# A change to a kernel

A Trainium2 kernel in raw Bass. Each change is traced through the code before it is run; then its result is given, and at the end why.

## The inputs

From the reference program:

~~~python
D_MODEL = 1024
BATCH = 1
SEQ = 512
DEPTH = 2
N_MEM = 256
A_HEADS = 8
A_HEAD_DIM = 64
A_WIDTH = A_HEADS * A_HEAD_DIM
KV_RANK = 128
IDX_HEADS = 8
IDX_DIM = 32
TOPK_MAX = 256
Q_BLOCK = 128
POOL_WINDOWS = (2, 4, 8, 16)
N_POOL_GROUPS = 4
POOL_GROUP = 64
POOL_WIDTH = N_POOL_GROUPS * POOL_GROUP
C_HEADS = 4
C_HEAD_DIM = 64
C_WIDTH = C_HEADS * C_HEAD_DIM
N_BRANCH = 3
REL_BUCKETS = 32
REL_MAX_DIST = 128
D_FF = 2816
EPS = 1e-6
NEG = -1e30
IN_SPLITS = (A_WIDTH, KV_RANK, IDX_HEADS * IDX_DIM, IDX_DIM, IDX_HEADS,
             POOL_WIDTH, C_WIDTH, N_BRANCH * D_MODEL)
IN_WIDTH = sum(IN_SPLITS)
kernel_name = "hybrid_dsa_pool_memattn_macaron"
_drawn_inputs = setup_inputs
def setup_inputs(seed: int = 0) -> dict:
    key = jax.random.key(seed)
    ks = jax.random.split(key, 24)
    f32 = jnp.float32
    L = DEPTH
    def nrm(k, shape, fan_in):
        return jax.random.normal(k, shape, f32) * fan_in ** -0.5
    def gain(k, shape):
        return 1.0 + 0.05 * jax.random.normal(k, shape, f32)
    return {
        "x": jax.random.normal(ks[0], (BATCH, SEQ, D_MODEL), f32),
        "mem": jax.random.normal(ks[1], (BATCH, N_MEM, D_MODEL), f32),
        "rel_bias": 0.5 * jax.random.normal(ks[2], (REL_BUCKETS, A_HEADS), f32),
        "ffn1_norm": gain(ks[3], (L, D_MODEL)),
        "ffn1_w_in": nrm(ks[4], (L, D_MODEL, 2 * D_FF), D_MODEL),
        "ffn1_w_out": nrm(ks[5], (L, D_FF, D_MODEL), D_FF),
        "mix_norm": gain(ks[6], (L, D_MODEL)),
        "w_in": nrm(ks[7], (L, D_MODEL, IN_WIDTH), D_MODEL),
        "kv_norm": gain(ks[8], (L, KV_RANK)),
        "w_uk": nrm(ks[9], (L, KV_RANK, A_HEADS, A_HEAD_DIM), KV_RANK),
        "w_uv": nrm(ks[10], (L, KV_RANK, A_HEADS, A_HEAD_DIM), KV_RANK),
        "w_pool": nrm(ks[11], (L, N_POOL_GROUPS, POOL_GROUP, POOL_GROUP), POOL_GROUP),
        "pool_scale": gain(ks[12], (L, POOL_WIDTH)),
        "mem_norm": gain(ks[13], (L, D_MODEL)),
        "w_mem_kv": nrm(ks[14], (L, D_MODEL, 2 * C_WIDTH), D_MODEL),
        "w_branch_a": nrm(ks[15], (L, A_WIDTH, D_MODEL), A_WIDTH),
        "w_branch_b": nrm(ks[16], (L, POOL_WIDTH, D_MODEL), POOL_WIDTH),
        "w_branch_c": nrm(ks[17], (L, C_WIDTH, D_MODEL), C_WIDTH),
        "w_out": nrm(ks[18], (L, D_MODEL, D_MODEL), D_MODEL),
        "ffn2_norm": gain(ks[19], (L, D_MODEL)),
        "ffn2_w_in": nrm(ks[20], (L, D_MODEL, 2 * D_FF), D_MODEL),
        "ffn2_w_out": nrm(ks[21], (L, D_FF, D_MODEL), D_FF),
        "final_norm": gain(ks[22], (D_MODEL,)),
    }
def setup_inputs(seed=0):
    import zlib
    import numpy as np
    out = dict(_drawn_inputs(seed))
    spreads = {}
    factors = {'kv_norm': 4.947, 'mem_norm': 8.0}
    for name, (base, spread) in spreads.items():
        noise = np.random.default_rng([zlib.crc32(name.encode()), seed]).standard_normal(out[name].shape)
        drawn = base * np.exp(spread * noise) if base else spread * noise
        out[name] = __import__('jax').numpy.asarray(drawn.astype(out[name].dtype))
    for name, factor in factors.items():
        out[name] = (out[name] * factor).astype(out[name].dtype)
    return out
~~~

## The kernel

This version passes the check below. Parts that the changes do not touch are left out, as marked.

~~~python
import math
from collections import namedtuple
from contextlib import ExitStack
import numpy as np
import concourse.bass as bass
from concourse import mybir
F32 = mybir.dt.float32
F32R = mybir.dt.float32r
ALU = mybir.AluOpType
ACT = mybir.ActivationFunctionType
AX = mybir.AxisListType
P = 128
D = 1024
T = 512
L = 2
M = 256
KD = D // P
# ... lines 18 to 21 left out
IH = 8
ID = 32
# ... lines 24 to 35 left out
RAW_SLOTS, SPLIT_SLOTS, BANKS = 2, 4, 4
TH = T // 2
GROUPS = {"A": (0, 8), "B": (8, 8), "C": (16, 6)}
COUPLES = (0, 4, 1, 5, 2, 6, 3, 7)
N_OUT = GROUPS["C"][1]
# ... lines 41 to 82 left out
assert UNITS % SPLIT_SLOTS == 0 and CHUNKS % BANKS == 0
G_MIX, G_FFN2, G_NEXT, G_MEM, G_KV, G_POOL = 0, 8, 16, 24, 32, 33
W_POOL, W_UK, W_UV, N_PAR = 35, 163, 675, 1187
K_ID, K_ONE, K_CAUSAL, K_COUNT, K_GAIN, N_CONST = 0, 128, 256, 384, 416, 424
N_SCORES = 3 * IH
NBIAS = 384
N_WARM = 2
LOW_LAG = 2
SCALED_TWICE = (6, 7)
FIRST_PIECES = 4
# ... lines 93 to 98 stand in the diff
    for qb in range(QB):
        a = [("A", qb, h) for h in range(H)]
        if late:
            a.insert(3, late)
        if qb + 1 < QB:
# ... lines 104 to 201 left out
        rows = slice(64 * (g % 2), 64 * (g % 2) + 64)
# ... lines 203 to 208 left out
def trunk(nc, xT, memT, wA, wO, wC, wM, wR, par, const, hot, out, bias_once, bias_rows):
    ctx = ExitStack()
    with ctx:
        def sb(name, shape, dt=F32, scope=ctx):
            return scope.enter_context(nc.sbuf_tensor(name, shape, dt))
        def sem(name):
            return ctx.enter_context(nc.semaphore(name))
# ... lines 216 to 233 left out
        rms = sb("rms", [P, T])
        ssq = sb("ssq", [P, T])
        ta = sb("ta", [P, T])
        over_d = sb("over_d", [P, P], F32R)
# ... lines 238 to 262 left out
            gate_a = sb("gate_a", [P, KD, T], F32, mix)
# ... lines 264 to 343 left out
        def rounds_to(g, name):
            return 5 * g + ("A11", "A12", "S3", "S2", "S1").index(name) + 1
        def pool_lows_to(g, name):
            return 4 * g + ("A11", "A12", "S3", "S1").index(name) + 1
# ... lines 348 to 357 left out
        def last_k(l, f):
            return ffn_at(l, f) * N_K + N_K - 1
        def hidden_row(p):
            if p.group == "C":
                hi, lo, n = (earlyH, earlyL, p.at) if p.at < 2 else (far4H, far4L, p.at - 2)
                return hi[:, n, :], lo[:, n, :]
            if p.at < 4:
                return near4H[:, p.at, :], near4L[:, p.at, :]
            return far4H[:, p.at - 4, :], far4L[:, p.at - 4, :]
        def made_in(p):
            return obank if p.kind == "S" else bank[2]
        def summed(f_at, p):
            return 3 * k_couple_at(f_at, p) + (3 if p.at >= 4 else 1)
        u_first, c_first = (0, U_FFN2), (0, C_FFN2)
        def masks(qb):
            return causal if qb == 0 else picks[qb][:, :]
        def gain(at, k):
            return pr[:, bass.ds(at + k, 1)]
        bank = [ctx.enter_context(nc.psum_tensor(f"bank{i}", [P, 512], F32)) for i in range(BANKS - 2)]
        banks_two = ctx.enter_context(nc.psum_tensor("banks_two", [P, 2, 512], F32))
        bank += [banks_two[:, i, :] for i in range(2)]
        sbank = [ctx.enter_context(nc.psum_tensor(f"sbank{i}", [P, 512], F32)) for i in range(2)]
        tbank = ctx.enter_context(nc.psum_tensor("tbank", [P, 512], F32))
        obank = ctx.enter_context(nc.psum_tensor("obank", [P, 512], F32))
# ... lines 382 to 396 left out
        evacuated = sem("evacuated")
# ... lines 398 to 405 left out
        late_low = sem("late_low")
# ... lines 407 to 430 left out
        h_added = sem("h_added")
        u_high = sem("u_high")
        squared = sem("squared")
        u_ready = sem("u_ready")
        ssq_added = sem("ssq_added")
# ... lines 436 to 438 left out
        norm_mean = sem("norm_mean")
        norm_root = sem("norm_root")
        norm_taken = sem("norm_taken")
# ... lines 442 to 487 left out
        gate_exp = sem("gate_exp")
        gate_ready = sem("gate_ready")
        merged_sum = sem("merged_sum")
        merged_high = sem("merged_high")
# ... lines 492 to 497 stand in the diff
            return l * UNITS + (u + 1 + SPLIT_SLOTS)
        def chunk_at(l, c):
            return l * CHUNKS + (c + 1 + BANKS)
        def slot_used(eng, l, f, p, name):
# ... lines 502 to 506 left out
            else:
                before = g - 2 if name == "S3" else g - 1
                eng.wait_ge(product_done, 7 * before + PRODUCTS.index(name) + 1)
# ... lines 510 to 529 left out
        def _(sp):
            def load_half(l, s, half):
                ready = head_landed[s] if half == 0 else raw_landed[s]
                cols = slice(half * 4 * P, half * 4 * P + 4 * P)
                sp.dma_start(raw[:, s, cols], wA[bass.ds(l * 88 + s, 1), :, cols].rearrange("a p n -> p (a n)")
                             ).then_inc(ready, 16)
            def first_units(l, s0, s1):
                for s in range(s0, s1):
                    sp.wait_ge(split_done, l * UNITS + (s + 1))
# ... lines 539 to 551 left out
            def layer(l):
# ... lines 553 to 571 left out
                def load_seven(f, p, src):
                    g = k_at(l, f, p)
                    for q in ("A11", "A12", "A21", "A22"):
                        s, half = int(q[1]) - 1, int(q[2]) - 1
# ... lines 576 to 589 left out
                def ffn_units(f):
                    unit = u_first[f]
                    for p in FLOW:
                        if p.kind == "S":
                            for s in range(2):
                                if p.unit + s < RAW_SLOTS and f == 0:
                                    continue
                                sp.wait_ge(split_done, l * UNITS + unit + p.unit + s + 1)
                                sp.dma_start(raw[:, s, :], wA[l * 88 + 44 * f + 2 * p.at + s, :, :]
                                             ).then_inc(raw_landed[s], 16)
                        elif p.kind == "K":
                            if f == 0 and (p.group, p.at) == ("C", 4):
                                sp.wait_ge(product_done, 7 * k_at(l, f, pair_of("O", "B", 3)) + 7)
                                sp.dma_start(mem[:, :, :], memT).then_inc(mem_loaded, 16)
                            n = l * 88 + 44 * f + 2 * (GROUPS[p.group][0] + p.at)
                            load_seven(f, p, lambda s: wA[n + s, :, :])
                        else:
                            if f == 0 and (p.group, p.at) == ("A", 0):
                                sp.wait_ge(token_ready, 4 * ffn_at(l, f) + 4)
                                sp.dma_start(pr[:, :], par[l, :, :]).then_inc(par_loaded, 16)
# ... lines 610 to 613 left out
                    for q in ("A11", "A12", "A21", "A22"):
                        quarters_free(q, last_k(l, f))
                    units(wC, 16, KD * f, KD, N_OUT * P, unit + OUT_UNIT)
                ffn_units(0)
                units(wM, 48, 0, 24, 1024, U_MEM)
                with sp.Fori(0, 2) as j:
                    for i in range(12):
                        f, kind = i // 3, i % 3
                        s = (U_GBC + i) % RAW_SLOTS
                        sp.wait_ge(split_done, l * UNITS + j * 12 + (U_GBC + i + 1))
# ... lines 624 to 627 left out
                        sp.dma_start(raw[:, s, 0:1024 if kind < 2 else 512],
                                     src.rearrange("a p n -> p (a n)")).then_inc(raw_landed[s], 16)
                units(wR, 16, KD, KD, 512, U_BA)
                units(wM, 48, 40, KD, 1024, U_WO)
                ffn_units(1)
            for l in range(L):
# ... lines 634 to 644 stand in the diff
                pool.sem_inc(split_done, 1)
            def split(l, group, unit, w, cols):
                slot = w % RAW_SLOTS
                pool.wait_ge(raw_landed[slot], (l * (UNITS // RAW_SLOTS) + group) * 16 + 16)
                apart(pool, (unit_used, unit + 1))
                pool.tensor_scalar(wH[:, w, 0:cols], raw[:, slot, 0:cols], 1.0, 0.0, ALU.mult, ALU.add
                                   ).then_inc(rounded, 1)
                pool.wait_ge(rounded, unit + 1)
                pool.tensor_tensor(wL[:, w, 0:cols], raw[:, slot, 0:cols], wH[:, w, 0:cols].bitcast(F32),
                                   ALU.subtract).then_inc(split_done, 1)
            def split_piece(l, nth, s, half):
                unit, slot = l * UNITS + s, s % RAW_SLOTS
                landed = (l * (UNITS // RAW_SLOTS) + s // RAW_SLOTS) * 16 + 16
                if half == 0:
# ... lines 659 to 665 left out
                cols = slice(half * 4 * P, half * 4 * P + 4 * P)
                pool.tensor_scalar(wH[:, s, cols], raw[:, slot, cols], 1.0, 0.0, ALU.mult, ALU.add
                                   ).then_inc(piece_high, 1)
                pool.wait_ge(piece_high, l * (2 * FIRST_PIECES) + (nth + 1))
                low = pool.tensor_tensor(wL[:, s, cols], raw[:, slot, cols], wH[:, s, cols].bitcast(F32),
                                         ALU.subtract)
                low.then_inc(first_piece if half == 0 else split_done, 1)
                if half == 1:
                    pool.sem_inc(rounded, 1)
            for l in range(L):
# ... lines 676 to 703 left out
                def couple_sums(f, p):
                    n, j = 3 * s_couple_at(ffn_at(l, f), p), p.at % 4
                    left, right = slice(0, TH), slice(TH, T)
# ... lines 707 to 739 left out
                def ffn_units(f):
# ... lines 741 to 743 left out
                    for p in FLOW:
                        if p.kind == "S":
                            for u in (p.unit, p.unit + 1):
                                if f == 0 and u < FIRST_PIECES:
                                    continue
# ... lines 749 to 755 left out
                        if before is not None and second_of(before):
                            (couple_sums if before.kind == "S" else couple_lows)(f, before)
                        if before is not None and before.kind == "O" and f == 0:
                            add_mem(before)
                    first = u_first[f] + OUT_UNIT
                    for s in range(SPLIT_SLOTS):
                        pool.wait_ge(product_done, slots_left(last_k(l, f), s))
                        split(l, (first + s) // RAW_SLOTS, l * UNITS + first + s, s, N_OUT * P)
                    units(first, KD, N_OUT * P, skip=1)
                ffn_units(0)
                units(U_MEM, 24, 1024)
                with pool.Fori(0, 2) as j:
                    for i in range(12):
                        split(l, j * (12 // RAW_SLOTS) + (U_GBC + i) // RAW_SLOTS, l * UNITS + j * 12 + (U_GBC + i),
                              (U_GBC + i) % SPLIT_SLOTS, 1024 if i % 3 < 2 else 512)
# ... lines 771 to 779 stand in the diff
                pe.sem_inc(unit_used, 1)
            pe.sem_inc(norm_taken, 1)
            def take_unit(unit):
                pe.wait_ge(split_done, unit + 1 + RAW_SLOTS)
            def free_bank(chunk):
                pe.wait_ge(evacuated, chunk + 1)
            def exact(dst, w, tiles, hi, lo, first=True, last=True, before=None, within=None):
                for i, (t, k) in enumerate(tiles):
# ... lines 788 to 790 left out
                    pe.matmul(dst, a, hi[:, k, :], start=first and i == 0, stop=False)
                    pe.matmul(dst, b, hi[:, k, :], start=False, stop=False)
                    mm = pe.matmul(dst, a, lo[:, k, :], start=False, stop=last and i == len(tiles) - 1)
                    if within and i in within:
                        within[i]()
                return mm
            def mean_square(weights, src, n, cols=T, dst=obank):
                pe.wait_ge(norm_taken, n)
                pe.matmul(dst[:, 0:cols], weights, src[:, 0:cols], start=True, stop=True).then_inc(norm_mean, 1)
            def mean_of_halves(n_split, n):
                pe.wait_ge(norm_taken, n)
                pe.wait_ge(ssq_low, n_split)
                pe.matmul(obank[:, :], over_d[:, :], ssqH[:, :], start=True, stop=False)
                pe.matmul(obank[:, :], over_d[:, :], ssqL[:, :], start=False, stop=True).then_inc(norm_mean, 1)
            def rows_later(dst, w, ready, high, low):
# ... lines 806 to 811 left out
                for k in range(KD):
                    low(k)
                    mm = pe.matmul(dst, wH[:, w, k * P:(k + 1) * P], u0L[:, k, :], start=False, stop=k == KD - 1)
# ... lines 815 to 819 left out
            pe.matmul(tbank[0:H, 0:NBIAS], rel_sb, hot_sb, start=True, stop=True).then_inc(bias_full, 1)
            def launch_units():
# ... lines 822 to 832 left out
                for half in range(2):
                    rows = range(4 * half, 4 * half + 4)
                    for u in range(2):
# ... lines 836 to 840 left out
                        for n in range(4 + lag):
                            if n < 4:
                                high(u, rows[n])
                            if n >= lag:
                                mm = low(u, rows[n - lag])
                        if half == 1:
                            mm.then_inc(unit_used, 1)
            for l in range(L):
                def ffn(f, u_from, ssq_count, norm_n):
# ... lines 850 to 859 left out
                    def standard(p):
# ... lines 861 to 867 left out
                        for i in range(2):
# ... lines 869 to 872 left out
                            def weights(k):
# ... lines 874 to 888 left out
                    def product(dst, g, name, token, begin=False, end=False):
                        n = weights_at(name, g)
                        for k in range(4):
                            cols = slice((4 * n + k) * P, (4 * n + k) * P + P)
                            a, b = wH_flat[:, cols], wL_flat[:, cols]
                            hi, lo = token(k)
                            pe.matmul(dst, a, hi, start=begin and k == 0, stop=False)
                            pe.matmul(dst, b, hi, start=False, stop=False)
                            mm = pe.matmul(dst, a, lo, start=False, stop=end and k == 3)
                        mm.then_inc(product_done, 1)
                    def row(p, k, second):
                        cols = slice(TH * second, TH * second + TH)
# ... lines 901 to 905 left out
                    def sum_of(p, j, n):
                        at = {1: 0, 4: 1, 2: 2, 3: 3}[n]
                        cols = slice(TH * (at % 2), TH * (at % 2) + TH)
# ... lines 909 to 914 left out
                    def seven_products(p):
# ... lines 916 to 936 left out
                            pe.wait_ge(couple_sum, summed(ffn_at(l, f), before))
                        pe.wait_ge(late_low, 2 * g + 1)
                        product(bank[2][:, low], g, "A22", lambda k: sum_of(p, k, 4), begin=True)
                        pe.wait_ge(late_low, 2 * g + 2)
# ... lines 941 to 947 stand in the diff
                                    pe.wait_ge(pair_done, k_at(l, f, p) + 1)
# ... lines 949 to 959 stand in the diff
                            take_unit(u + i)
                            if i < 2:
                                rows(i, range(N_OUT - 1))
                            else:
                                rows(i, range(N_OUT)).then_inc(unit_used, 1)
# ... lines 965 to 970 stand in the diff
                        else:
                            seven_products(p)
                    if f == 0:
                        pe.wait_ge(mem_ssq, l * KD + KD)
                        pe.wait_ge(late_low, 2 * last_k(l, f) + 2)
                        mean_square(over_d[:, :].bitcast(F32), mem_rms, l * 5 + 2, M, tbank)
                    outs()
                ffn(0, 0, 8, 1)
                for i in range(4):
                    take_unit(l * UNITS + (U_MEM + i))
                    if i < 3:
                        free_bank(l * CHUNKS + (C_MEM + i))
                    w = (U_MEM + i) % SPLIT_SLOTS
                    if i < 2:
                        for k in range(KD):
# ... lines 986 to 989 left out
                            mm = pe.matmul(bank[i][:, 0:M], a, mem_lo[:, k, :], start=False, stop=k == KD - 1)
                    else:
                        if i == 2:
                            free_bank(l * CHUNKS + (C_MEM + 3))
                        for mb in range(2):
                            rows = slice(mb * P, (mb + 1) * P)
                            for t in range(4):
# ... lines 997 to 1001 left out
                                mm = pe.matmul(dst, mem_lo[:, k, rows], a, start=False, stop=k == KD - 1)
                    mm.then_inc(unit_used, 1)
# ... lines 1004 to 1032 left out
                def logits(i):
# ... lines 1034 to 1045 left out
                    if kind == "C":
                        if i == 0:
                            pe.wait_ge(evacuated, chunk_at(l, C_IN + 5))
                        for j in range(2):
                            for g in range(2):
                                rows = slice(64 * g, 64 * g + 64)
                                mm = pe.matmul(dst[g][:, j * M:(j + 1) * M], qc[rows, j, a * P:(a + 1) * P],
# ... lines 1053 to 1056 left out
                    elif kind == "B":
                        apart(pe, free, (pooled, l * 4 + 4))
                        for j in range(2):
                            rows = slice(64 * j, 64 * j + 64)
                            mm = pe.matmul(dst[rows, :], pr[rows, W_POOL + 64 * a:W_POOL + 64 * a + 64],
# ... lines 1062 to 1110 left out
                def values(i):
# ... lines 1112 to 1116 left out
                    if paired(i):
# ... lines 1118 to 1122 left out
                        for kb in range(a + 1):
# ... lines 1124 to 1126 left out
                            mm = pe.matmul(pair, c_tokH[:, keys], ptL[a][:, kb, :], start=False, stop=kb == a)
                        mm.then_inc(v_full, 2)
                        return
                    if kind == "C":
                        if a:
                            pe.wait_ge(yc_ready, l * 8 + 2 * a)
                        for j in range(2):
                            for mb in range(2):
                                for g in range(2):
                                    mm = pe.matmul(obank[64 * g:64 * g + 64, j * P:(j + 1) * P],
# ... lines 1137 to 1142 left out
                    else:
# ... lines 1144 to 1150 left out
                        for kb in range(a + 1):
                            mm = pe.matmul(obank[:, region], c_tok[:, kb, :],
# ... lines 1153 to 1163 left out
                for at in SLOTS:
# ... lines 1165 to 1177 left out
                    else:
# ... lines 1179 to 1186 left out
                        exact(bank[(c + 1) % BANKS][:, :], w, [(2, 6), (3, 7)], yH, yL).then_inc(unit_used, 1)
                    if at == ("in", 2):
                        apart(pe, (ik_ready, l * 3 + 3))
                        for qb in range(QB):
                            mm = pe.transpose(tbank[:, qb * IH:(qb + 1) * IH], iwT[:, qb * P:(qb + 1) * P],
                                              cst[0:8, K_ID:K_ID + 8])
                        mm.then_inc(iw_full, 1)
                        pe.wait_ge(ckv_squared, l + 1)
                        mean_square(over_r[:, :], ckv_sq, l * 5 + 4)
                    if at == ("in", 6):
                        pe.wait_ge(ckv_ready, l + 1)
                        pe.wait_ge(iw_ready, l + 1)
                        for kb in range(QB):
                            mm = pe.transpose(tbank[:, kb * P:(kb + 1) * P], ckv[:, kb * P:(kb + 1) * P], ident)
                        mm.then_inc(c_full, 1)
# ... lines 1202 to 1204 left out
                for f in range(KD):
                    take_unit(l * UNITS + (U_BA + f))
                    free_bank(l * CHUNKS + (C_BA + f))
                    if f == 0:
                        pe.wait_ge(ya_ready, l * 4 + 4)
                    exact(bank[(C_BA + f) % BANKS][:, :], (U_BA + f) % SPLIT_SLOTS, [(k, k) for k in range(4)],
                          yaH, yaL).then_inc(unit_used, 1)
                for f in range(KD):
                    take_unit(l * UNITS + (U_WO + f))
                    free_bank(l * CHUNKS + (C_WO + f))
                    ready = None
                    if f == 0:
                        def ready(k):
                            pe.wait_ge(evacuated, chunk_at(l, C_BA + k))
# ... lines 1219 to 1234 stand in the diff
                own.wait()
                act.activation(dst, dst, ACT.Exp, scale=-0.5).then_inc(norm_root, 1)
            def round_sums(n_sums):
                act.wait_ge(ssq_added, n_sums)
                act.activation(ssqH[:, :], ssq[:, :], ACT.Copy).then_inc(ssq_high, 1)
# ... lines 1240 to 1246 left out
            act.preload_act_table_set("sigmoid_and_others")
            act.wait_ge(gain_loaded, 16)
            def first_square(k):
                if k >= 2:
                    act.wait_ge(ssq_added, k - 1)
                act.activation(sbank[k % 2][:, :], h[:, k, :], ACT.Square).then_inc(squared, 1)
            for k in range(KD):
                act.wait_ge(x_loaded[k], 16)
                act.activation(u0H[:, k, :], h[:, k, :], ACT.Copy,
                               scale=cst[:, K_GAIN + k:K_GAIN + k + 1]).then_inc(u_high, 1)
                if k in SCALED_TWICE:
                    act.activation(bank[k - 4][:, :], h[:, k, :], ACT.Copy,
                                   scale=cst[:, K_GAIN + k:K_GAIN + k + 1]).then_inc(x_scaled, 1)
# ... lines 1260 to 1262 left out
            act.activation(bias_table, tbank[0:H, 0:NBIAS], ACT.Copy).then_inc(bias_copied, 1)
            act.wait_ge(bias_copied, 1)
            act.dma_start(bias_once, bias_table).then_inc(bias_stored, 16)
            for l in range(L):
                def ffn(f, root_n):
# ... lines 1268 to 1324 left out
                    def high(p):
                        hi, src = hidden_row(p)[0], made_in(p)[:, :]
# ... lines 1327 to 1495 left out
                def take_values(i):
                    kind, a, b = STEPS[i]
                    m = SOFTMAX.index(i)
                    if kind == "C":
                        act.wait_ge(v_full, l * N_SOFT + (m + 1))
                        rows = slice(64 * b, 64 * b + 64)
# ... lines 1502 to 1528 left out
                def score(s):
# ... lines 1530 to 1532 left out
                    act.activation(sbank[n % 2][:, 0:width], sbank[n % 2][:, 0:width], ACT.Relu,
                                   scale=ID ** -0.5).then_inc(relu_ready, 1)
                for at in SLOTS:
# ... lines 1536 to 1539 left out
                    if at == ("in", 0):
# ... lines 1541 to 1544 left out
                        act.activation(iwT, misc[ID:ID + IH, :], ACT.Copy).then_inc(ik_ready, 1)
                    if at == ("in", 1):
                        act.wait_ge(evacuated, chunk_at(l, C_IN + 1))
                        act.activation(ckv_sq, ckv[:, :], ACT.Square).then_inc(ckv_squared, 1)
                    if at == ("in", 2):
                        root(l * 5 + 4, ckv_rms)
                    if at in (("in", 2), ("in", 3)):
                        c = i - 2
                        act.wait_ge(evacuated, chunk_at(l, C_IN + i))
                        act.activation(iqH[:, c, :], iq[:, c, P:T], ACT.Copy).then_inc(iq_high, 1)
                        act.wait_ge(iq_high, l * 2 + (c + 1))
                        for j in range(4):
                            for g in (0, 2):
                                act.activation(iq_stack[ID * g:ID * g + ID, 4 * c + j, :],
                                               iqH[ID * j:ID * j + ID, c, :], ACT.Copy).then_inc(iq_stacked, 1)
# ... lines 1560 to 1567 left out
                    if gate_at is not None and not end:
                        gate(gate_at)
                for f in range(KD):
                    act.activation(gate_a[:, f, :], gate_a[:, f, :], ACT.Sigmoid).then_inc(gate_ready, 1)
                for f in range(KD):
                    act.wait_ge(merged_sum, l * KD + (f + 1))
                    act.activation(u1H[:, f, :], bank[(C_BA + f) % BANKS][:, :], ACT.Copy).then_inc(merged_high, 1)
                for k in range(KD):
                    src = bank[(C_WO + k) % BANKS][:, :]
                    act.wait_ge(h_added, l * 24 + (8 + k + 1))
                    act.activation(u0H[:, k, :], src, ACT.Copy,
                                   scale=pr[:, G_FFN2 + k:G_FFN2 + k + 1]).then_inc(u_high, 1)
                    act.wait_ge(evacuated, chunk_at(l, C_WO + k))
                    act.wait_ge(ssq_added, l * 24 + (16 + k - 1))
                    act.activation(sbank[k % 2][:, :], h[:, k, :], ACT.Square).then_inc(squared, 1)
                ffn(1, 5)
                if l < L - 1:
                    for k in range(KD):
# ... lines 1586 to 1607 stand in the diff
            for _b in range(BANKS):
                dve.sem_inc(evacuated, 1)
            def inverse_rms(n, dst, cols=T, src=obank, into=None):
                mean = src[:, 0:cols]
                dve.wait_ge(norm_root, n)
                own.done(dve.scalar_tensor_tensor(mean, mean, EPS, dst, ALU.add, ALU.mult))
                own.wait()
                own.done(dve.scalar_tensor_tensor(mean, mean, -0.5, dst, ALU.mult, ALU.mult))
                own.wait()
                own.done(dve.scalar_tensor_tensor(dst if into is None else into, mean, 1.5, dst, ALU.add, ALU.mult))
                own.wait()
                dve.sem_inc(norm_taken, 1)
            def low_sums(n_split):
                dve.wait_ge(ssq_high, n_split)
                dve.tensor_tensor(ssqL[:, :], ssq[:, :], ssqH[:, :].bitcast(F32), ALU.subtract).then_inc(ssq_low, 1)
            own.done(dve.memset(over_r[:, :], 1.0 / R))
            own.wait()
            dve.tensor_scalar(over_d[:, :], over_r[:, :], R / D, None, ALU.mult).then_inc(weights_set, 2)
            dve.memset(eps[:, :], EPS).then_inc(weights_set, 1)
            dve.memset(ta[:, :], 0.0).then_inc(warm_ready, 1)
            own.done(dve.memset(ssq[:, :], 0.0))
            own.wait()
            dve.wait_ge(gain_loaded, 16)
            def first_low(k):
                dve.wait_ge(x_loaded[k], 16)
                dve.wait_ge(u_high, k + 1)
                if k in SCALED_TWICE:
                    dve.wait_ge(x_scaled, SCALED_TWICE.index(k) + 1)
# ... lines 1636 to 1640 left out
            def first_sum(k):
                dve.wait_ge(squared, k + 1)
                if k:
                    dve.wait_ge(ssq_added, k)
                dve.tensor_tensor(ssq[:, :], sbank[k % 2][:, :], ssq[:, :], ALU.add).then_inc(ssq_added, 1)
# ... lines 1646 to 1651 left out
            for l in range(L):
# ... lines 1653 to 2052 left out
                for at in SLOTS:
# ... lines 2054 to 2094 left out
                    if at in (("in", 2), ("in", 3)):
                        c = i - 2
                        dve.wait_ge(iq_high, l * 2 + (c + 1))
                        for j in range(4):
                            rows = slice(ID * j, ID * j + ID)
                            dve.tensor_tensor(iq_stack[ID:2 * ID, 4 * c + j, :], iq[rows, c, P:T],
                                              iqH[rows, c, :].bitcast(F32), ALU.subtract).then_inc(iq_low, 1)
# ... lines 2102 to 2110 left out
                def merged_low(f):
                    dve.wait_ge(merged_high, l * KD + (f + 1))
                    dve.tensor_tensor(u1L[:, f, :], bank[(C_BA + f) % BANKS][:, :], u1H[:, f, :].bitcast(F32),
                                      ALU.subtract).then_inc(evacuated, 1)
                for f in range(KD):
                    merged = bank[(C_BA + f) % BANKS][:, :]
                    dve.wait_ge(unit_used, unit_at(l, U_BA + f))
                    dve.wait_ge(gate_ready, l * KD + (f + 1))
                    own.done(dve.tensor_tensor(merged, merged, gate_a[:, f, :], ALU.mult))
# ... lines 2120 to 2122 left out
                    if f == 0:
                        dve.wait_ge(evacuated, chunk_at(l, C_BA - 1))
                    dve.tensor_tensor(merged, merged, part[:, f, :], ALU.add).then_inc(merged_sum, 1)
                merged_low(KD - 1)
                own.done(dve.memset(ssq[:, :], 0.0))
                own.restart()
                for k in range(KD):
                    dve.wait_ge(unit_used, unit_at(l, U_WO + k))
                    finish_h(k, bank[(C_WO + k) % BANKS][:, :], sbank[k % 2][:, :], 1.0,
                             l * 24 + (16 + k + 1), G_FFN2, u0H, u0L)
                ffn(1, 5)
                if l < L - 1:
                    own.restart()
                    for k in range(KD):
# ... lines 2137 to 2157 stand in the diff
def lay_out(i):
    a = {n: np.asarray(v) for n, v in i.items()}
    cat, flat = np.concatenate, lambda t: t.reshape(t.shape[0], P, -1)
    wA, wO, wC, wM, wR, par = [], [], [], [], [], []
    per_part = lambda g: g.reshape(-1, P).T
    for l in range(L):
# ... lines 2164 to 2172 left out
        cols = [at["misc"], at["ckv"], at["iq"], at["iq"] + P, at["qc"], at["qc"] + P]
        cols += [at["q"] + P * c for c in range(4)] + [at["z"], at["z"] + P] + [at["gate"] + P * f for f in range(KD)]
        for f in range(KD):
            cols += [at["gate"] + D + P * f, at["gate"] + 2 * D + P * f]
# ... lines 2177 to 2183 left out
        after = a["ffn1_norm"][l + 1] if l + 1 < L else a["final_norm"]
# ... lines 2185 to 2208 left out
~~~

## The check

Each version is built for the chip and then run in the instruction-level simulator with its race detector on. The run must end, and the outputs must be finite and agree with the reference within bounds. A version can fail by a data race, a semaphore race, a deadlock, NaN or inf, wrong values, a read of memory that it has not written, or a refusal by the build. The simulator fills memory that was never written with NaN and refuses most reads of bytes that still belong to an earlier tile.

## Change 1, to the kernel above

~~~diff
--- before.py
+++ after.py
@@ -93,6 +93,8 @@
 PIECE_ORDER = ((0, 0), (1, 0), (0, 1), (1, 1), (2, 0), (2, 1), (3, 0), (3, 1))
 LAST_BY_VECTOR = (4, 5, 6, 7, 2, 3)
 LAST_BY_POOL = (0, 1)
+FIRST_STORED = (("v", 0), ("v", 1), ("p", 0), ("v", 2), ("v", 3), ("p", 1), ("v", 4), ("v", 5))
+HALVED = (6, 7)
 def attention_steps():
     s = [("C", qb, hp) for qb in range(QB) for hp in range(2)] + [("Q", 0, 0)]
     late = None
@@ -492,6 +494,7 @@
         out_ready = sem("out_ready")
         out_stored = [sem(f"out_stored{k}") for k in range(KD)]
         out_ready_pool = sem("out_ready_pool")
+        half_row = sem("half_row")
         vector_step = sem("vector_step")
         scalar_step = sem("scalar_step")
         def unit_at(l, u):
@@ -634,11 +637,19 @@
                 layer(l)
                 if l < L - 1:
                     first_units(l + 1, 0, RAW_SLOTS)
+            for maker, n in FIRST_STORED:
+                if maker == "v":
+                    k = LAST_BY_VECTOR[n]
+                    sp.wait_ge(out_ready, n + 1)
+                else:
+                    k = LAST_BY_POOL[n]
+                    sp.wait_ge(out_ready_pool, n + 1)
+                sp.dma_start(out[:, k, 0:TH], gate_a[:, k, 0:TH]).then_inc(out_stored[k], 16)
             for n, k in enumerate(LAST_BY_VECTOR):
-                sp.wait_ge(out_ready, n + 1)
-                sp.dma_start(out[:, k, :], gate_a[:, k, :]).then_inc(out_stored[k], 16)
+                sp.wait_ge(out_ready, len(LAST_BY_VECTOR) + n + 1)
+                sp.dma_start(out[:, k, TH:T], gate_a[:, k, TH:T]).then_inc(out_stored[k], 16)
             for k in LAST_BY_VECTOR:
-                sp.wait_ge(out_stored[k], 16)
+                sp.wait_ge(out_stored[k], 32)
         @block.gpsimd
         def _(pool):
             for _s in range(RAW_SLOTS):
@@ -771,9 +782,12 @@
                 units(U_BA, KD, 512)
                 units(U_WO, KD, 1024)
                 ffn_units(1)
-            pool.wait_ge(norm_taken, L * 5 + 2)
-            for k in LAST_BY_POOL:
-                pool.tensor_tensor(gate_a[:, k, :], h[:, k, :], rms[:, :], ALU.mult).then_inc(out_ready_pool, 1)
+            for half in range(2):
+                cols = slice(half * TH, half * TH + TH)
+                pool.wait_ge(norm_taken, L * 5 + 2 + half)
+                for k in LAST_BY_POOL:
+                    pool.tensor_tensor(gate_a[:, k, cols], h[:, k, cols], rms[:, cols], ALU.mult
+                                       ).then_inc(out_ready_pool, 1)
         @block.tensor
         def _(pe):
             for _s in range(SPLIT_SLOTS):
@@ -941,7 +955,8 @@
                         product(bank[2][:, high], g, "S4", lambda k: row(p, 4 + k, 1), end=True)
                     def outs():
                         u, c = l * UNITS + unit + OUT_UNIT, l * CHUNKS + chunk + OUT_CHUNK
-                        def rows(i, ks):
+                        def rows(i, ks, cols=slice(0, T)):
+                            dst = bank[i % BANKS][:, cols]
                             for k in ks:
                                 p = pair_of("K", "C", k)
                                 if i < 2:
@@ -949,11 +964,35 @@
                                 w = i % SPLIT_SLOTS
                                 a, b = wH[:, w, k * P:(k + 1) * P], wL[:, w, k * P:(k + 1) * P]
                                 hi, lo = hidden_row(p)
-                                pe.matmul(bank[i % BANKS][:, :], a, hi, start=k == 0, stop=False)
-                                pe.matmul(bank[i % BANKS][:, :], b, hi, start=False, stop=False)
-                                mm = pe.matmul(bank[i % BANKS][:, :], a, lo, start=False, stop=k == N_OUT - 1)
+                                pe.matmul(dst, a, hi[:, cols], start=k == 0, stop=False)
+                                pe.matmul(dst, b, hi[:, cols], start=False, stop=False)
+                                mm = pe.matmul(dst, a, lo[:, cols], start=False, stop=k == N_OUT - 1)
                             return mm
+                        def last_halves():
+                            left, right = slice(0, TH), slice(TH, T)
+                            weights = over_d[:, :].bitcast(F32)
+                            for i in HALVED:
+                                free_bank(c + i)
+                                take_unit(u + i)
+                                rows(i, range(N_OUT), left).then_inc(half_row, 1)
+                            pe.wait_ge(norm_taken, L * 5 + 1)
+                            pe.wait_ge(ssq_added, L * 24 + 7)
+                            pe.matmul(obank[:, left], weights, ssq[:, left], start=True, stop=False)
+                            rows(HALVED[0], range(3), right)
+                            pe.wait_ge(squared, L * 24 + 8)
+                            pe.matmul(obank[:, left], weights, ta[:, left], start=False, stop=True
+                                      ).then_inc(norm_mean, 1)
+                            rows(HALVED[0], range(3, N_OUT), right).then_inc(half_row, 1)
+                            rows(HALVED[1], range(N_OUT), right).then_inc(half_row, 1)
+                            pe.wait_ge(ssq_added, L * 24 + 8)
+                            pe.matmul(obank[:, right], weights, ssq[:, right], start=True, stop=False)
+                            pe.wait_ge(squared, L * 24 + 10)
+                            pe.matmul(obank[:, right], weights, ta[:, right], start=False, stop=True
+                                      ).then_inc(norm_mean, 1)
+                        ends = l == L - 1 and f == 1
                         for i in range(KD):
+                            if ends and i in HALVED:
+                                continue
                             free_bank(c + i)
                             if i < BANKS:
                                 mixed_bank(i, last_k(l, f) + 1)
@@ -965,6 +1004,8 @@
                             if i == 1:
                                 for first in range(2):
                                     rows(first, (N_OUT - 1,)).then_inc(unit_used, 1)
+                        if ends:
+                            last_halves()
                     for p in FLOW:
                         if p.kind == "S":
                             standard(p)
@@ -1219,16 +1260,12 @@
                     exact(bank[(C_WO + f) % BANKS][:, :], (U_WO + f) % SPLIT_SLOTS, [(k, k) for k in range(KD)],
                           u1H, u1L, before=ready).then_inc(unit_used, 1)
                 ffn(1, 16, 24, 5)
-            pe.wait_ge(norm_taken, L * 5 + 1)
-            pe.wait_ge(ssq_added, L * 24 + 7)
-            pe.matmul(obank[:, :], over_d[:, :].bitcast(F32), ssq[:, :], start=True, stop=False)
-            pe.wait_ge(squared, L * 24 + 8)
-            pe.matmul(obank[:, :], over_d[:, :].bitcast(F32), ta[:, :], start=False, stop=True).then_inc(norm_mean, 1)
         @block.scalar
         def _(act):
             own = Steps(act, scalar_step)
-            def root(n, dst, cols=T, src=obank):
-                act.preload_act_table_set("natural_log_exp_and_others")
+            def root(n, dst, cols=T, src=obank, table=True):
+                if table:
+                    act.preload_act_table_set("natural_log_exp_and_others")
                 act.wait_ge(weights_set, 3)
                 act.wait_ge(norm_mean, n)
                 own.done(act.activation(dst, src[:, 0:cols], ACT.Ln, bias=eps[:, 0:1]))
@@ -1586,22 +1623,28 @@
                         last_row(k, C_FFN2, 24, G_NEXT, u0H)
                 else:
                     act.preload_act_table_set("natural_log_exp_and_others")
-                    for k in range(KD):
+                    for k in range(HALVED[0]):
                         act.wait_ge(h_added, l * 24 + (16 + k + 1))
-                        if k >= 2 and k < KD - 1:
+                        if k >= 2:
                             act.wait_ge(ssq_added, l * 24 + (24 + k - 1))
-                        act.activation(sbank[k % 2][:, :] if k < KD - 1 else ta[:, :], bank[k % BANKS][:, :],
-                                       ACT.Square).then_inc(squared, 1)
+                        act.activation(sbank[k % 2][:, :], bank[k % BANKS][:, :], ACT.Square).then_inc(squared, 1)
                         if k < 4:
                             act.activation(h[:, k, :], bank[k % BANKS][:, :], ACT.Copy,
                                            scale=gain(G_NEXT, k)).then_inc(evacuated, 1)
                 own.restart()
-            root(L * 5 + 1, rms[:, :])
+            for half in range(2):
+                cols = slice(half * TH, half * TH + TH)
+                act.wait_ge(h_added, L * 24 - 8 + 7 + 2 * half)
+                act.wait_ge(ssq_added, L * 24 + 5)
+                act.activation(sbank[0][:, cols], bank[HALVED[0] % BANKS][:, cols], ACT.Square).then_inc(squared, 1)
+                act.wait_ge(h_added, L * 24 - 8 + 8 + 2 * half)
+                act.activation(ta[:, cols], bank[HALVED[1] % BANKS][:, cols], ACT.Square).then_inc(squared, 1)
+                root(L * 5 + 1 + half, rms[:, cols], TH, obank[:, cols], table=False)
             for n, k in enumerate(LAST_BY_POOL):
-                act.wait_ge(out_ready_pool, n + 1)
-                act.dma_start(out[:, k, :], gate_a[:, k, :]).then_inc(out_stored[k], 16)
+                act.wait_ge(out_ready_pool, len(LAST_BY_POOL) + n + 1)
+                act.dma_start(out[:, k, TH:T], gate_a[:, k, TH:T]).then_inc(out_stored[k], 16)
             for k in LAST_BY_POOL:
-                act.wait_ge(out_stored[k], 16)
+                act.wait_ge(out_stored[k], 32)
         @block.vector
         def _(dve):
             own = Steps(dve, vector_step)
@@ -2137,21 +2180,42 @@
                         last_row(k, U_FFN2, 24, G_NEXT, u0H, u0L)
                     own.restart()
             own.restart()
-            for k in range(KD):
+            for k in range(HALVED[0]):
                 total = bank[k % BANKS][:, :]
                 dve.wait_ge(unit_used, unit_at(L - 1, U_FFN2 + OUT_UNIT + k))
                 dve.scalar_tensor_tensor(total, total, 0.5, h[:, k, :], ALU.mult, ALU.add).then_inc(h_added, 1)
-                if k < KD - 1:
-                    dve.wait_ge(squared, L * 24 + (k + 1))
-                    dve.wait_ge(ssq_added, L * 24 + k)
-                    dve.tensor_tensor(ssq[:, :], sbank[k % 2][:, :], ssq[:, :], ALU.add).then_inc(ssq_added, 1)
-            inverse_rms(L * 5 + 1, rms[:, :])
+                dve.wait_ge(squared, L * 24 + (k + 1))
+                dve.wait_ge(ssq_added, L * 24 + k)
+                dve.tensor_tensor(ssq[:, :], sbank[k % 2][:, :], ssq[:, :], ALU.add).then_inc(ssq_added, 1)
+            def add_half(n, cols):
+                k = HALVED[n % 2]
+                total = bank[k % BANKS][:, cols]
+                dve.wait_ge(half_row, n + 1)
+                dve.scalar_tensor_tensor(total, total, 0.5, h[:, k, cols], ALU.mult, ALU.add).then_inc(h_added, 1)
+            def add_half_square(n, cols):
+                dve.wait_ge(squared, L * 24 + 7 + n)
+                dve.wait_ge(ssq_added, L * 24 + 6)
+                dve.tensor_tensor(ssq[:, cols], sbank[0][:, cols], ssq[:, cols], ALU.add).then_inc(ssq_added, 1)
+            def last_out(k, cols):
+                if k >= 4:
+                    dve.scalar_tensor_tensor(gate_a[:, k, cols], bank[k % BANKS][:, cols], gain(G_NEXT, k),
+                                             rms[:, cols], ALU.mult, ALU.mult).then_inc(out_ready, 1)
+                else:
+                    dve.tensor_tensor(gate_a[:, k, cols], h[:, k, cols], rms[:, cols], ALU.mult).then_inc(out_ready, 1)
+            left, right = slice(0, TH), slice(TH, T)
+            add_half(0, left)
+            add_half_square(0, left)
+            add_half(1, left)
+            inverse_rms(L * 5 + 1, rms[:, left], TH, obank[:, left])
+            add_half(2, right)
+            last_out(LAST_BY_VECTOR[0], left)
+            add_half_square(2, right)
+            add_half(3, right)
+            for k in LAST_BY_VECTOR[1:]:
+                last_out(k, left)
+            inverse_rms(L * 5 + 2, rms[:, right], TH, obank[:, right])
             for k in LAST_BY_VECTOR:
-                if k >= 4:
-                    dve.scalar_tensor_tensor(gate_a[:, k, :], bank[k % BANKS][:, :], gain(G_NEXT, k), rms[:, :],
-                                             ALU.mult, ALU.mult).then_inc(out_ready, 1)
-                else:
-                    dve.tensor_tensor(gate_a[:, k, :], h[:, k, :], rms[:, :], ALU.mult).then_inc(out_ready, 1)
+                last_out(k, right)
 def tiles(w):
     k, n = w.shape
     return w.reshape(k // P, P, n // P, P).transpose(2, 1, 0, 3)
~~~

### Trace

1. The hunks in order.
   - Constants `FIRST_STORED` and `HALVED = (6, 7)`.
   - New semaphore `half_row`.
   - SP stores of `out` from `gate_a` in column halves; `out_stored[k]` now reaches 32.
   - Pool outputs k=0,1 per half, after `norm_taken` 12 then 13 (L=2).
   - `rows` gains `cols`; `last_halves` splits output rows 6 and 7 (banks 2, 3) and moves the final mean into it (`obank` halves).
   - The old PE tail is removed.
   - `root` gains `table`.
   - ACT squares row 6 into `sbank[0]` and row 7 into `ta`, per half.
   - DVE tail: `add_half`, `add_half_square`, `last_out`, two `inverse_rms` calls.

2. Counts on `h_added`. The DVE loop over k=0..5 ends at L*24-8+6 = 46, and the four `add_half` calls give 47, 48, 49, 50. ACT waits `L * 24 - 8 + 7 + 2 * half`, so 47 and 49 for row 6, and 48 and 50 for row 7. The order of calls (6 left, 7 left, 6 right, 7 right) matches `HALVED[n % 2]` and PE's `half_row` increments 1, 2, 3, 4. These agree.

3. Counts on `squared` and `ssq_added`.
   - The loops bring both to 54.
   - ACT then raises `squared` to 55 (6 left), 56 (7 left), 57 (6 right), 58 (7 right).
   - `add_half_square(0)` waits 48+7+0 = 55, and `add_half_square(2)` waits 57.
   - They raise `ssq_added` to 55 and 56. PE waits 55 and 56 for the ssq parts, and 56 and 58 for the `ta` parts.
   - All values fit.

4. Counts on the norm semaphores. PE waits `norm_taken` 11, reached after the tenth `inverse_rms` plus the initial increment. The halves raise `norm_mean` and `norm_root` to 11 and 12, and `norm_taken` to 12 and 13, which Pool awaits. `root` receives `obank[:, cols]` and slices `0:TH` of it, so the widths are 256 on both sides.

5. Can the engines deadlock?
   - PE writes 6 left and 7 left after `free_bank`; ACT's k=2 and k=3 copies free those banks.
   - DVE adds 6 left, ACT squares, DVE sums to 55, DVE adds 7 left, ACT squares to 56.
   - PE has meanwhile passed `ssq_added` 55; it issues three right-hand rows, then the left mean.
   - ACT and DVE finish the left norm while PE finishes rows 6 and 7 right.
   - DVE's `add_half(2)` meets `half_row` 3; ACT gives `squared` 57; DVE sums to 56; `add_half(3)` meets 4; ACT gives 58; PE closes the right mean.
   - No cycle appears.
   - The missing `unit_used` increments for units 6 and 7 have no printed consumer: the DVE loop now stops at k=5, and no later unit reuses their slots.

6. Do PE writes collide with other engines in banks 2 and 3, where both column halves share one bank?
   - PE starts 6 right only after `ssq_added` 55. That value follows `add_half(0, left)` and the ACT square of bank 2 left, since DVE waited `squared` 55.
   - 7 right is issued after `squared` 56, which follows `add_half(1, left)` and the ACT read of bank 3.
   - `add_half(2, right)` touches bank 2 after `half_row` 3, when PE has moved to bank 3.
   - `last_out(4, left)` reads bank 0, which PE has left. `last_out` of 5, 6, 7 comes after `half_row` 4.
   - No PE collision remains.

7. Does `start` on a right half spoil a left sum? The Trainium skill's PSUM page says the first matmul clears the bits of the whole 2 KiB bank while leaving the data. In banks 2 and 3 the left group is complete before the right begins, so nothing accumulates there later. In `obank` the left pair closes before the right pair opens; the rows issued between go to banks 2 and 3. The values survive.

8. Does PE's write to `obank[:, right]` meet the norm's work on `obank[:, left]`? PE waits `ssq_added` 56, issued by DVE after the left `inverse_rms`, whose steps are each awaited. ACT's Ln and Exp precede `norm_root` 11, which DVE awaited. Ordered.

9. Can ACT and DVE meet in one bank? After `add_half(3, right)`, ACT squares bank 3 right into `ta`, while DVE continues through 5 left (bank 1) and 6 left (bank 2) to 7 left (bank 3). No wait orders that DVE read after the ACT read. The skill's PSUM page counts even two reads of one bank by these engines as a collision. Both are reads of disjoint columns. By the engine formulas ACT needs roughly 360 ns for 256 columns, while DVE spends about 390 ns on each of two earlier instructions, so they should not overlap in time. This is a gap in ordering without overlapping bytes or a write. Bank 2 has no such gap: DVE awaited `squared` 57 first.

10. Are the SBUF temporaries safe?
    - `sbank[0]` left is written after `ssq_added` 53, the k=4 sum that read it. The right half follows `h_added` 49, after DVE's left sum.
    - `ssq` right is summed while PE may read only `ssq` left.
    - `ta` halves are disjoint.
    - `rms` left is final before Pool or `last_out` reads it, and ACT later writes only the right.

11. Same-engine reads in DVE: the page on VectorE warns that a read after a write needs a semaphore. `last_out(6, left)` follows `squared` 55, which depended on `add_half(0)`. `last_out(7, left)` follows `norm_root` 11, which depended on `add_half(1)` through ACT and PE. The right halves follow `squared` 57 and `norm_root` 12. The k=2,3 copies in `h` by ACT precede PE's `free_bank` for rows 6 and 7, hence `half_row`.

12. Stores. SP waits `out_ready` 1..6 for left and 7..12 for right; DVE produces exactly six and six in `LAST_BY_VECTOR` order. Pool gives 1, 2 then 3, 4; SP awaits 1 and 2, ACT 3 and 4. `out_stored[k]` gets two increments of 16, and each waiter needs the full 32, so no partial count releases it.

13. `gate_a` is allocated in scope `mix`, and is now written while PE still reads hidden rows for 6 and 7 right. Formerly the writes came after all rows. Whether `earlyH` or `far4H` share those bytes is in lines left out, so no fault can be shown.

14. Operands: Pool uses SBUF only, each DVE instruction has at most one PSUM tensor, and output slices of 256 columns fit one bank. `table=False` is backed by the preload before the last row loop, and only Square, Copy, Ln and Exp follow, as before.

15. The forecast is a pass. The riskiest printed access is PE's right-half writing of banks 2 and 3, closed by the waits on `ssq_added` 55 and `squared` 56. What remains is the read pair of step 9 and the unseen placement of step 13, either of which would appear as a race.

Verdict before the run: it passes the check (chance of passing: 68 in 100).

### Result

The version failed with a data race.

~~~text
PsumBankConflict: PSUM bank conflict (core 0): Activation READ(banks_two) and the earlier DVE READ(banks_two) both use PSUM bank 3, partitions 0-31, and nothing orders them: the earlier instruction is DVE instruction #2733 and engine Activation is only synchronized with DVE instructions through #2730.
Prior Instruction I-32474 : DVE TensorScalarPtr out=[dt.float32@gate_a_set+3584:[[4096, 128], [1, 256]]] in=[dt.float32@banks_two_set+512:[[1024, 128], [1, 256]], dt.float32@pr_set+23:[[1187, 128], [1, 1]], dt.float32@rms_set:[[512, 128], [1, 256]]] op0=AluOpType.mult reverse0=False op1=AluOpType.mult reverse1=False apply_transpose=False is_tensor_scalar_addr=False is_scalar_tensor_tensor=True is_tensor_tensor_scan=False negate_second_output=False  update:S[out_ready]++1
Current Instruction I-25833 : ACT Activation wait:S[h_added]>=50 out=[dt.float32@ta_set+256:[[512, 128], [1, 256]]] in=[dt.float32@banks_two_set+768:[[1024, 128], [1, 256]], 0, 1, 0] func=ActivationFunctionType.Square  update:S[squared]++1
~~~

## Trying a fix

Step 9 found it: DVE #2733 is `last_out(7, left)`, reading bank 3, with nothing ordering it against ACT's square at `h_added` 50. ACT knows DVE only through #2730, `add_half(3, right)`. DVE must await `squared` 58 before row 7's left output, leaving rows 5 and 6 free.

~~~diff
--- before.py
+++ after.py
@@ -2213,4 +2213,6 @@
             add_half(3, right)
             for k in LAST_BY_VECTOR[1:]:
+                if k == HALVED[1]:
+                    dve.wait_ge(squared, L * 24 + 10)
                 last_out(k, left)
             inverse_rms(L * 5 + 2, rms[:, right], TH, obank[:, right])
~~~

ACT's square of bank 3 right raises `squared` to 58, so the new wait puts DVE's read of that bank after it. ACT needs only `h_added` 50, already given by `add_half(3, right)`, so no cycle forms. The count 58 is the last and the one PE awaits. Bank 2 is covered by the wait for 57. A fault behind the first, in the right-hand outputs or the final stores, remains the main risk, and a modest one. Chance of passing: 88 in 100.

The patched version passed the check.

The run confirms that the wait for `squared` 58 closes the pair; the patched version was not run on a chip. It cures the fault and keeps the halving. DVE queue order also holds back the left outputs of rows 2 and 3, which read `h` and need no such wait, so some overlap with ACT is given up. Placing row 7 last in `LAST_BY_VECTOR` would free both; that order was not run.

## Why change 1 failed

The rule is bank ownership: the skill page on PSUM says that two engines may not access one bank in the same quadrant at once, reads against reads and disjoint columns included. Before the change a single `inverse_rms` stood after all squares, so its wait on `norm_root` protected every bank that the outputs read.

A chip raises `PSUM_COLLISION` and returns wrong data if the reads overlap.

The trace in hindsight. Step 9 found the very pair that failed, then closed it by timing, about 360 ns for ACT against two DVE instructions of about 390 ns, and by "without overlapping bytes or a write". Neither is a defence. The PSUM page that the step cited counts such reads, and the check asks for an order, which a duration estimate is not.

Step 15 then weighed an ordering fault certain in the program text as a residue and forecast a pass.

Step 10 lists `sbank[0]` among the SBUF temporaries, but `sbank` comes from `nc.psum_tensor`, so its whole bank needed an order between ACT and DVE; the waits that steps 3 and 10 name give one together, and the result of step 10 holds.

Step 13 shows no fault, and the patched version still writes `gate_a` in that place.

To carry over. When a change splits a PSUM bank's columns so that two halves are processed at different times, check the accesses of PE, ACT and DVE, reads included, for an order between the engines by bank and quadrant. Do not accept an estimated duration or disjoint columns in its place.
